# A change to a kernel

A Trainium2 kernel in raw Bass. Each change is traced through the code before it is run; then its result is given, and at the end why.

## The inputs

From the reference program:

~~~python
D_MODEL = 1024
BATCH = 1
SEQ = 1024
DEPTH = 1
DEC_BATCH = 8
DEC_SEQ = 16
PAST_LEN = 128
CHUNK = 64
N_META = 16
QBLOCK = 128
H_A = 4
DK_A = 32
DV_A = 64
GATE_RANK = 16
GATE_TAU = 16.0
H_B = 4
DH_B = 64
CONV_W = 4
H_C = 8
HKV_C = 2
DH_C = 64
H_IDX = 4
D_IDX = 32
TOPK_KEYS = 256
N_EXPERTS = 16
N_GROUPS = 4
TOPK_GROUPS = 1
TOP_K = 2
D_EXPERT = 256
W_A = H_A * DV_A
W_B = H_B * DH_B
W_C = H_C * DH_C
D_MIX = W_A + W_B + W_C
LN_EPS = 1e-5
ALPHA = (2 * DEPTH) ** 0.25
BETA = (8 * DEPTH) ** -0.25
_SPLITS = (
    ('a_q', H_A * DK_A), ('a_k', H_A * DK_A), ('a_v', W_A), ('a_g', GATE_RANK), ('a_r', W_A),
    ('b_qk', 2 * W_B), ('b_v', W_B), ('b_i', H_B), ('b_f', H_B), ('b_o', W_B),
    ('c_q', W_C), ('c_k', HKV_C * DH_C), ('c_v', HKV_C * DH_C),
    ('c_qi', H_IDX * D_IDX), ('c_w', H_IDX), ('c_ki', D_IDX),
)
D_IN = sum(n for _, n in _SPLITS)
kernel_name = 'hybrid_gla_mlstm_dsa_moe_stream_step'
~~~

The reference program's inputs, by name, type and shape:

~~~text
x_prompt: float32 [1, 1024, 1024]
x_sample: float32 [8, 16, 1024]
cache_k: float32 [1, 8, 128, 2, 64]
cache_v: float32 [1, 8, 128, 2, 64]
cache_kidx: float32 [1, 8, 128, 32]
state_gla: float32 [1, 8, 4, 32, 64]
state_mlstm_c: float32 [1, 8, 4, 64, 64]
state_mlstm_n: float32 [1, 8, 4, 64]
state_mlstm_m: float32 [1, 8, 4]
state_conv: float32 [1, 8, 3, 512]
meta_tokens: float32 [16, 1024]
ln_in_g: float32 [1024]
ln_in_b: float32 [1024]
w_in: float32 [1, 1024, 2748]
b_in: float32 [1, 2748]
w_gla_gate: float32 [1, 16, 128]
b_gla_gate: float32 [1, 128]
g_gla_norm: float32 [1, 256]
conv_w: float32 [1, 4, 512]
conv_b: float32 [1, 512]
b_forget: float32 [1, 4]
g_mlstm_norm: float32 [1, 256]
w_out: float32 [1, 1024, 1024]
ln1_g: float32 [1, 1024]
ln1_b: float32 [1, 1024]
w_router: float32 [1024, 16]
b_router: float32 [16]
w_gate: float32 [1, 16, 1024, 256]
w_up: float32 [1, 16, 1024, 256]
w_down: float32 [1, 16, 256, 1024]
ln2_g: float32 [1, 1024]
ln2_b: float32 [1, 1024]
~~~

## The kernel

This version passes the check below. Parts that the changes do not touch are left out, as marked.

~~~python
from contextlib import ExitStack
import concourse.bass as bass
import numpy as np
from concourse import mybir
F32 = mybir.dt.float32
I32 = mybir.dt.int32
U32 = mybir.dt.uint32
BF16 = mybir.dt.bfloat16
ALU = mybir.AluOpType
ACT = mybir.ActivationFunctionType
AX = mybir.AxisListType
ds = bass.ds
P = 128
D = 1024
KD = D // P
SEQ, NSEQ, SLEN, META = 1024, 8, 16, 16
NT = SEQ // P
# ... lines 18 to 21 left out
ALL = TOK + META
PROMPT = META + SEQ
PAST = 128
# ... lines 25 to 28 left out
TOPK_P, TOPK_S = 256, (PAST + SLEN) // 4
# ... lines 30 to 35 left out
TINY = float(np.finfo(np.float32).tiny)
# ... lines 37 to 39 left out
F_QI, F_KI, F_AQ, F_AK, F_BQ, F_BK, F_CQ, F_CK = 0, 1, 2, 3, 4, 6, 8, 12
FM = 13
UNIT = 64
# ... lines 43 to 58 left out
    def link(self, ins):
        self.k += 1
        ins.then_inc(self.sem, 1)
        self.eng.wait_ge(self.sem, self.base + self.k)
# ... lines 63 to 90 left out
def phase_norm_in(nc, m, d):
    with ExitStack() as ctx:
# ... lines 93 to 105 left out
        last = slice(2 * TG, 3 * TG)
# ... lines 107 to 204 left out
            def _(pe):
                def turn(t):
                    rows = rows_of(t)
                    pe.wait_ge(normal_ready, t + 1)
                    for b in range(2):
                        if t >= 2:
                            pe.wait_ge((low_copied, high_copied)[b], t - 1)
                        for k in range(4):
                            mm = nc.tensor.transpose(pT[2 * (t % 2) + b][:, k, 0:rows], x[0:rows, t, (4 * b + k) * P:(4 * b + k + 1) * P],
                                                     cols(m, "ident")[0:rows, 0:rows])
                        mm.then_inc(turned, 1)
                def tokens(t):
                    if t == 0:
                        pe.wait_ge(wtm_last_in, 32)
                    pe.wait_ge(low_copied, t + 1)
                    pe.wait_ge(high_copied, t + 1)
                    if t >= 4:
                        pe.wait_ge(tm_done, t - 3)
                    for k in range(KD):
                        mm = nc.tensor.matmul(pK[t % 4][:, 0:TG], m.hT[:, k, place(t):place(t) + P], m.wtm[:, k, last],
                                              start=k == 0, stop=k == KD - 1)
                    mm.then_inc(tm_ready, 1)
                pe.wait_ge(consts_in, 16)
                turn(0)
                for t in range(1, TT + 1):
                    turn(t)
                    tokens(t - 1)
SK = 2 * P
NK = [META + P * (t + 1) for t in range(NT)] + [SK]
KEY_AT = [sum(NK[:t]) for t in range(TT + 1)]
LATE = (NT - 2, NT - 1)
EXTRA = 4
SCORE_AT = [sum(NK[s] for s in range(t) if (s in LATE) == (t in LATE)) for t in range(TT)] + [
    sum(NK[t] for t in range(TT) if t not in LATE) + EXTRA]
def spans_of(n):
    parts = -(-n // 512)
    width = -(-n // parts // 16) * 16
    return [(a, min(a + width, n)) for a in range(0, n, width)]
def key_spans(t):
    return spans_of(NK[t]) if t < NT else [(0, SK)]
def q_cols(t):
    return slice(META + P * t, META + P * t + P)
def score_of(m, score, t, a, b):
    buf = m.late_score if t in LATE else score
    return buf[:, SCORE_AT[t] + a:SCORE_AT[t] + b]
def key_bias(nc, own, m, t, taken):
    N, at = NK[t], KEY_AT[t]
    if taken is None:
        own.link(nc.vector.memset(m.bias[:, at:at + N], 0.0))
    else:
        own.link(nc.vector.tensor_scalar(m.bias[:, at:at + N], taken, TAKEN, NEG, ALU.not_equal, ALU.mult))
    if t < NT:
        own.link(nc.vector.memset(m.bias[0:64, at + N - 64:at + N], NEG))
    else:
        own.link(nc.vector.tensor_tensor(m.bias[:, at + P:at + N], m.bias[:, at + P:at + N], cols(m, "otherseq"), ALU.add))
def rows_to(sp, m, d, name, landed):
    c, width = {"k": (CK, 128), "v": (CV, 128), "kidx": (CI, DI)}[name]
    out = d["p_" + name]
    sp.dma_start(out[0:META, :], m.tm[0:META, MT, c:c + width]).then_inc(landed, 16)
    sp.dma_start(out[META:PROMPT, :].rearrange("(j p) c -> p j c", p=P), m.tm[:, 0:NT, c:c + width]).then_inc(landed, 16)
    sp.dma_start(d["s_" + name], m.tm[:, SAMPLE, c:c + width]).then_inc(landed, 16)
def phase_project(nc, m, d):
    with ExitStack() as ctx:
        sem = Semaphores(nc, "p2_")
        sem.made += [m.wtm_in, m.normal_out]
        m.bias = m.at("key_bias", [P, KEY_AT[TT]], m.END - TT * 1024 - BIAS_BYTES, BF16)
        al = Bump(m, "p2_", m.SCR, m.END - TT * 1024 - BIAS_BYTES)
        al.o += 2 * KD * P * 4
        w, score = m.wfm, al("score", [P, SCORE_AT[TT]])
        hist, up, wc = al("hist", [P, 4, NSEQ, 3]), al("up", [P, NSEQ, SLEN + 3]), al("wc", [P, 4, 5])
        last_p, last_s = al("last_p", [P, 4, 3]), al("last_s", [P, 4, NSEQ, 3])
        both = Bump(m, "p2_", al.o, al.o + 8192)
        relu = al("relu", [P, 4, 512])
        acc, part = both("acc", [P, ALL]), both("part", [P, PROMPT // 2 + P])
        al = Bump(m, "p2_", m.END - TT * 1024, m.END)
        m.late_score = al("late_score", [P, sum(NK[t] for t in LATE)])
        late_spare = al("late_spare", [P, NK[1]])
        bfm, top, one = cols(m, "bfm"), al("top", [P, 8]), al("one", [P, 1])
        chosen = [t for t in range(NT) if NK[t] > TOPK_P]
        cnt, need = al("cnt", [P, len(chosen)]), al("need", [P, len(chosen)])
        best, trial, step = (al(n, [P, len(chosen)], I32) for n in ("best", "trial", "step"))
        by_act = [(i, t) for i, t in enumerate(chosen) if t in LATE]
        by_dve = [(i, t) for i, t in enumerate(chosen) if t not in LATE]
        signs, low = al("signs", [P, len(by_act)]), al("low", [P, len(chosen)])
        al = Bump(m, "p2_", m.own_o, m.HTO)
        qiz, kiC = al("qiz", [P, NSEQ, P]), al("kiC", [P, NSEQ, P])
        ps = [ctx.enter_context(nc.psum_tensor(f"p2_{i}", [P, 512], F32)) for i in range(6)]
        w_in = [sem("w_in0"), sem("w_in1")]
        (ki_copied, kiC_in, fm_ready, fm_copied, tm_ready, tm_copied, bias_added, zeroed, qiz_ready,
         raw_ready, relu_ready, relu_used, dve_own, round_own, conv_in, pool_own, acc_ready, silu_ready, keys_scaled, conv_out, rows_ready, rows_copied,
         trial_ready, signs_ready) = (sem(n) for n in (
            "ki_copied kiC_in fm_ready fm_copied tm_ready tm_copied bias_added zeroed qiz_ready "
            "raw_ready relu_ready relu_used dve_own round_own conv_in pool_own acc_ready silu_ready keys_scaled conv_out rows_ready rows_copied "
            "trial_ready signs_ready").split())
        spans = [(0, 512), (512, 1024), (1024, ALL)]
        i_rows = lambda h: slice(DI * h, DI * h + DI)
        QUARTER = ALL // HI
        quarter = lambda j: slice(QUARTER * j, QUARTER * j + QUARTER)
        n_relu = HI * sum(len(key_spans(t)) for t in range(TT))
        others = [(t, g) for t in range(TT) for g in range(2)]
        order = []
        for t in range(TT):
            fill = 1 if t in (3, 5, 6, 7) else 0
            order += [("scores", t, 0)] + [("tokens", *x) for x in others[:fill]]
            others = others[fill:]
        order += [("tokens", MT, 0)] + [("tokens", *x) for x in others]
        groups = [(t, g) for kind, t, g in order if kind == "tokens"]
        uses = [("features", i) for i in range(6)]
        for kind, t, g in order:
            for i in range(HI * len(key_spans(t)) if kind == "scores" else 1):
                uses.append((kind, sum(1 for x in uses if x[0] == kind)))
        bank = {x: ps[i % 6] for i, x in enumerate(uses)}
        rows_of = lambda t: META if t == MT else P
        ctx.enter_context(sem)
        with nc.Block() as block:
            @block.sync
            def _(sp):
                sp.dma_start(kiC[:, :, :], d["kiT_cache"]).then_inc(kiC_in, 16)
                sp.wait_ge(m.normal_out, 16 * TT)
                sp.dma_start(hist[:, :, :, :], d["conv_hist"]).then_inc(conv_in, 16)
                sp.dma_start(wc[:, :, :], d["conv_wb"]).then_inc(conv_in, 16)
                with sp.Fori(1, FM // 2) as r:
                    for u in range(2):
                        sp.wait_ge(fm_ready, 6 * r + (3 * u - 3))
                        sp.dma_start(w[:, u, :, :], d["w_fm"][2 * r + u, :, :, :]).then_inc(w_in[u], 16)
                sp.wait_ge(fm_ready, 3 * FM - 6)
                sp.dma_start(w[:, 0, :, :], d["w_fm"][FM - 1, :, :, :]).then_inc(w_in[0], 16)
                sp.wait_ge(bias_added, len(groups))
                rows_to(sp, m, d, "v", m.rows_out)
                sp.wait_ge(acc_ready, 4)
                sp.dma_start(d["p_conv"].rearrange("c p j -> p c j"), last_p[:, :, :]).then_inc(conv_out, 16)
                sp.dma_start(d["s_conv"].rearrange("c p i j -> p c i j"), last_s[:, :, :, :]).then_inc(conv_out, 16)
                sp.wait_ge(conv_out, 32)
            @block.gpsimd
            def _(pool):
                nc.gpsimd.memset(qiz[:, :, :], 0.0).then_inc(zeroed, 1)
                pool.wait_ge(zeroed, 1)
                pool.wait_ge(fm_copied, 3)
                nc.gpsimd.tensor_copy(bass.AP(qiz, 0, [[NSEQ * P, P], [P + SLEN, NSEQ], [1, SLEN]]),
                                      m.fm[:, F_QI, PROMPT:ALL].rearrange("p (i t) -> p i t", t=SLEN)).then_inc(qiz_ready, 1)
                for n, (t, g) in enumerate(groups):
                    rows, c = rows_of(t), slice(g * TG, (g + 1) * TG) if t < MT else slice(0, TP)
                    pool.wait_ge(tm_copied, n + 1)
                    nc.gpsimd.tensor_tensor(m.tm[0:rows, t, c], m.tm[0:rows, t, c], m.btm[0:rows, c], ALU.add).then_inc(bias_added, 1)
                pool.wait_ge(conv_in, 32)
                pool.wait_ge(relu_used, n_relu)
                own = Chain(pool, pool_own)
                g = nc.gpsimd
                for c in range(4):
                    pool.wait_ge(fm_copied, 3 * (F_BQ + c) + 3)
                    if c:
                        pool.wait_ge(silu_ready, c)
                    u = m.fm[:, F_BQ + c, :]
                    us = u[:, PROMPT:ALL].rearrange("p (i t) -> p i t", i=NSEQ)
                    accs = acc[:, PROMPT:ALL].rearrange("p (i t) -> p i t", i=NSEQ)
                    tap = lambda j: wc[:, c, j:j + 1]
                    g.tensor_copy(last_p[:, c, :], u[:, PROMPT - 3:PROMPT])
                    g.tensor_copy(last_s[:, c, :, :], us[:, :, SLEN - 3:SLEN])
                    g.tensor_copy(up[:, :, 0:3], hist[:, c, :, :])
                    own.link(g.tensor_copy(up[:, :, 3:SLEN + 3], us))
                    g.tensor_scalar(acc[:, 0:PROMPT], u[:, 0:PROMPT], tap(3), tap(4), ALU.mult, ALU.add)
                    own.link(g.tensor_scalar(accs, up[:, :, 3:SLEN + 3], tap(3), tap(4), ALU.mult, ALU.add))
                    half = PROMPT // 2
                    parts = part[:, half:half + P].rearrange("p (i t) -> p i t", i=NSEQ)
                    for j in range(1, 4):
                        for x, y in ((j, half), (half, PROMPT)):
# ... lines 371 to 378 left out
            def _(pe):
                def tile(r, u, free):
                    if r:
                        pe.wait_ge(w_in[u], 16 * r)
                    for c, (a, b) in enumerate(spans):
# ... lines 384 to 446 left out
                for t in range(TT + 1):
                    if t >= 6:
                        pe.wait_ge(rows_copied, t - 5)
                    rows, stream = (P, q_cols(t)) if t < MT else (META, slice(0, META))
# ... lines 451 to 454 left out
            def _(act):
# ... lines 456 to 493 left out
                            n_raw += 1
                copies = [("tokens", n) for n in range(n_tm, len(groups))] + [("features", n) for n in range(6, 3 * FM)]
                done = 0
                def copy_to(last):
                    nonlocal done
                    while done < last:
                        kind, n = copies[done]
                        done += 1
                        if kind == "tokens":
                            token_copy(n)
                            continue
                        k, c = n // 3, n % 3
                        if c == 0 and k > F_BK and k % 2:
                            silu((k - F_BK - 1) // 2)
                        feature_copy(k, c)
                def silu(c):
                    act.wait_ge(acc_ready, c + 1)
                    nc.scalar.activation(m.fm[:, F_BQ + c, :], acc[:, :], ACT.Silu).then_inc(silu_ready, 1)
                for b in range(32):
                    act.wait_ge(trial_ready, b + 1)
                    for n, (i, t) in enumerate(by_act):
                        nc.scalar.activation(m.bias[:, KEY_AT[t]:KEY_AT[t] + NK[t]], score_of(m, score, t, 0, NK[t]), ACT.Sign, scale=-1.0,
                                             bias=trial[:, i:i + 1].bitcast(F32), accum_out=signs[:, n:n + 1]).then_inc(signs_ready, 1)
                    copy_to(3 * (b + 1) // 4)
                copy_to(len(groups) + 4)
                act.wait_ge(bias_added, len(groups))
                nc.scalar.activation(m.tm[:, 0:TT, AR:AR + 256], m.tm[:, 0:TT, AR:AR + 256], ACT.Silu)
                nc.scalar.activation(m.tm[:, 0:TT, BO:BO + 256], m.tm[:, 0:TT, BO:BO + 256], ACT.Sigmoid)
                copy_to(len(copies))
                silu(3)
                for t in range(TT + 1):
                    act.wait_ge(rows_ready, t + 1)
                    nc.scalar.copy(m.tm[0:rows_of(t), t, CK:CK + P + DI], ps[t % 6][0:rows_of(t), 0:P + DI]).then_inc(rows_copied, 1)
            @block.vector
            def _(dve):
                own = Chain(dve, dve_own)
                n_raw = 0
                def scores(t):
                    nonlocal n_raw
                    for a, b in key_spans(t):
                        for h in range(HI):
                            n_raw += 1
                            dve.wait_ge(relu_ready, n_raw)
                            r, out = relu[:, (n_raw - 1) % 4, 0:b - a], score_of(m, score, t, a, b)
                            if h == 0:
                                ins = nc.vector.tensor_scalar(out, r, m.tm[:, t, CW + h:CW + h + 1], None, ALU.mult)
                            else:
                                ins = nc.vector.scalar_tensor_tensor(out, r, m.tm[:, t, CW + h:CW + h + 1], out, ALU.mult, ALU.add)
                            ins.then_inc(relu_used, 1)
                            dve.wait_ge(relu_used, n_raw)
                    if t < NT:
                        own.link(nc.vector.memset(score_of(m, score, t, NK[t] - 64, NK[t])[0:64], NEG))
                    else:
                        own.link(nc.vector.memset(score[:, SCORE_AT[NT] + SK:SCORE_AT[TT]], 3e38))
                        new = score_of(m, score, NT, P, SK)
                        own.link(nc.vector.tensor_tensor(new, new, cols(m, "otherseq"), ALU.add))
                def count(limit, i, t, op=ALU.is_ge):
                    at = KEY_AT[t]
                    return nc.vector.tensor_scalar(m.bias[:, at:at + NK[t]], score_of(m, score, t, 0, NK[t]), limit, 0.0, op, ALU.add,
                                                   accum_out=cnt[:, i:i + 1])
                def enough(b, scale):
                    ins = nc.vector.tensor_scalar(step[:, 0:len(by_dve)], cnt[:, 0:len(by_dve)], float(TOPK_P), scale, ALU.is_ge, ALU.mult)
                    dve.wait_ge(signs_ready, len(by_act) * (b + 1))
                    for n, (i, t) in enumerate(by_act):
                        ins = nc.vector.tensor_scalar(step[:, i:i + 1], signs[:, n:n + 1], float(NK[t] - 2 * TOPK_P), scale, ALU.is_le, ALU.mult)
                    own.link(ins)
                def bit_search():
                    nc.vector.memset(trial[:, :], 0).then_inc(trial_ready, 1)
                    for i, t in by_dve:
                        ins = count(0.0, i, t)
                    own.link(ins)
                    enough(0, 1.0)
                    own.link(nc.vector.tensor_scalar(best[:, :], step[:, :], 1.0, None, ALU.subtract))
                    for b in range(31):
                        bit = cols(m, "bits")[:, b:b + 1].bitcast(I32)
                        nc.vector.tensor_tensor(trial[:, :], best[:, :], over(bit, [P, len(chosen)]), ALU.bitwise_xor).then_inc(trial_ready, 1)
                        dve.wait_ge(trial_ready, b + 2)
                        for i, t in by_dve:
                            ins = count(trial[:, i:i + 1].bitcast(F32), i, t)
                        own.link(ins)
                        enough(b + 1, float(1 << (30 - b)))
                        own.link(nc.vector.tensor_tensor(best[:, :], best[:, :], step[:, :], ALU.bitwise_xor))
                def settle():
                    a, z = by_act[0][0], by_act[-1][0] + 1
                    v, size = best[:, a:z].bitcast(F32), low[:, a:z]
                    own.link(nc.vector.scalar_tensor_tensor(size, v, -1.0, v, ALU.mult, ALU.max))
                    own.link(nc.vector.scalar_tensor_tensor(v, size, TINY, v, ALU.is_ge, ALU.mult))
                    for i, t in by_act:
                        x, tmp = score_of(m, score, t, 0, NK[t]), place_of(t)
                        count(best[:, i:i + 1].bitcast(F32), i, t, ALU.is_gt)
                        own.link(nc.vector.tensor_scalar(tmp, x, best[:, i:i + 1].bitcast(F32), 3e38, ALU.is_le, ALU.mult))
                        own.link(nc.vector.tensor_tensor_reduce(tmp, tmp, x, 1.0, 3e38, ALU.add, ALU.min, low[:, i:i + 1]))
                    own.link(nc.vector.scalar_tensor_tensor(size, cnt[:, a:z], float(TOPK_P), size, ALU.is_ge, ALU.mult))
                    own.link(nc.vector.scalar_tensor_tensor(v, cnt[:, a:z], float(TOPK_P), v, ALU.is_lt, ALU.mult))
# ... lines 588 to 600 stand in the diff
                        own.link(nc.vector.tensor_tensor_scan(tmp, over(one[:, 0:1], [P, N]), tie, 0.0, ALU.mult, ALU.add))
                        own.link(nc.vector.scalar_tensor_tensor(tmp, tmp, need[:, i:i + 1], tie, ALU.is_le, ALU.mult))
                        own.link(nc.vector.scalar_tensor_tensor(tmp, x, limit(i), tmp, ALU.is_gt, ALU.add))
                        own.link(nc.vector.tensor_scalar(tie, tmp, 0.0, NEG, ALU.is_equal, ALU.mult))
                        own.link(nc.vector.memset(m.bias[0:64, at + N - 64:at + N], NEG))
                def sample_keys():
                    src = score_of(m, score, NT, 0, SK + EXTRA)
                    for k in range((TOPK_S + EXTRA) // 8):
                        own.link(nc.vector.max(top[:, :], src))
                        own.link(nc.vector.match_replace(src, top[:, :], src, TAKEN))
                    key_bias(nc, own, m, NT, src[:, 0:SK])
                dve.wait_ge(fm_ready, 6)
                for j in range(2, HI):
                    for i in range(HI):
                        ins = nc.vector.tensor_scalar(m.fm[i_rows(i), F_KI, quarter(j)], ps[3][i_rows(j), 0:QUARTER],
                                                      bfm[i_rows(i), F_KI:F_KI + 1], None, ALU.add)
                ins.then_inc(ki_copied, 1)
                for t in range(TT):
                    scores(t)
                own.link(nc.vector.memset(one[:, :], 1.0))
# ... lines 621 to 628 stand in the diff
def phase_recurrent(nc, m, d):
    with ExitStack() as ctx:
        sem = Semaphores(nc, "p4_")
        sem.made += [m.rows_out]
        VE = DVA + 1
        NS, S_AT = 17, 16
        al = Bump(m, "p4_", m.HTO, m.CO)
        cum, z, soft, keep = (al(n, [P, ALL]) for n in ("cum", "z", "soft", "keep"))
        W, attm = al("W", [P, 2, 2, 2, P]), al("attm", [P, 2, HA, P])
        ex, opd = al("ex", [P, 2, 4, P]), al("opd", [P, 2, 4, P])
        S, C = al("S", [P, 256]), al("C", [P, 2, VE])
        gvz = Bump(m, "p4_", m.HTO + 2 * ALL * 4, m.HTO + 4 * ALL * 4)("gvz", [P, NSEQ, 256])
        al = Bump(m, "p4_", m.FMO, m.FMO + F_AQ * ALL * 4)
        S0, C0 = al("S0", [P, NSEQ, DVA]), al("C0", [P, 2, NSEQ, VE])
        kdT, kw, nlast = al("kdT", [P, 2, P]), al("kw", [P, 2, 256]), al("nlast", [P, 2, NSEQ])
        m.C0, m.nlast, m.states_out = C0, nlast, nc.alloc_semaphore("p6_states_out")
        al = Bump(m, "p4_", m.SCR, m.END - TT * 1024 - BIAS_BYTES)
        qbd = m.at("p4_qbd", [P, 2, HA, P], al.o)
        agT, gqz, mqz, mvz = al("agT", [RANK, ALL]), al("gqz", [P, NSEQ, P]), al("mqz", [P, 2, NSEQ, P]), al("mvz", [P, NSEQ, HB * VE])
        wg, bg, bf = al("wg", [RANK, P]), al("bg", [P, 1]), al("bf", [P, HB])
        tot, den, ones = al("tot", [P, 2, 2, VE]), al("den", [P, 2, 2]), al("ones", [P, P])
        fx, lf, gate, M = (al(n, [P, NS, HB]) for n in ("fx", "lf", "gate", "M"))
        arg, ms = al("arg", [P, 4, NS, HB]), al("ms", [P, 2, HB])
        xr, drop, local = al("xr", [P, P]), al("drop", [P, P]), al("local", [P, 2 * P])
        em, Me, drop2 = al("em", [P, HB, 9]), al("Me", [P, HB, 9]), al("drop2", [P, HB, 9])
        m0r, m0t = al("m0r", [P, NSEQ]), al("m0t", [P, HB])
        slb = al("slb", [P, 2, 16])
        mids, exm, kdm, rel_s, last_s = al("mids", [P, 3, NT + 1]), al("exm", [P, META]), al("kdm", [P, META]), al("rel_s", [P, P]), al("last_s", [P, P])
        kdTm, kwm = al("kdTm", [META, P]), al("kwm", [META, 256])
        MID, NEGM, CUM, LAST = range(4)
        QM, KE, KD_, QC = range(4)
        bk = ctx.enter_context(nc.psum_tensor("p4_b", [P, 8, 512], F32))
        gA, gO = (lambda h: bk[:, 0, P * h:P * h + P]), (lambda h: bk[:, 1, DVA * h:DVA * h + DVA])
        gK, gS, gS_AT = bk[:, 2, 0:P], bk[:, 2, P:P + 256], P
        mA = lambda e, p: bk[:, 3 + e, P * p:P * p + P]
        mI = lambda e, p: bk[:, 3 + e, 256 + VE * p:256 + VE * p + VE]
        pM = bk[:, 5, :].rearrange("p (h t) -> p h t", h=HB)
        mN, mC = (lambda e, p: bk[:, 6, VE * (2 * e + p):VE * (2 * e + p) + VE]), bk[:, 6, 260:260 + 2 * VE]
        mK = bk[:, 7, 0:256]
        p_cum, p_turn, p_back, p_dec = bk[:, 7, 256:324], bk[0:68, 7, 0:P], bk[:, 7, P:P + 108], bk[:, 7, 324:356]
        (par_in, f_in, m0_in, s0_in, c0_in, out, dve_own, act_own, pool_own, a_turned, aT_copied, z_ready, keep_ready, zeroed, mqz_ready,
         mvz_ready, gvz_ready, drop_ready, s_zeroed, pe_own) = (sem(n) for n in (
            "par_in f_in m0_in s0_in c0_in out dve_own act_own pool_own a_turned aT_copied z_ready keep_ready zeroed mqz_ready "
            "mvz_ready gvz_ready drop_ready s_zeroed pe_own").split())
        fx_ready, sp_ready, soft_ready, lf_ready, cum_ready, gate_ready, gate_turned, local_ready, back_ready, arg_ready, gates_ready, dec_ready, slb_ready, slb_exp = (
            sem(n) for n in "fx_ready sp_ready soft_ready lf_ready cum_ready gate_ready gate_turned local_ready back_ready arg_ready gates_ready dec_ready slb_ready slb_exp".split())
        scanned, exps_ready, kd_ready, qbd_ready, oper_ready, att_ready, attm_ready, kdT_ready, kdT_copied, g_inter, o_ready, o_copied, g_upd, g_state, g_done = (
            sem(n) for n in "scanned exps_ready kd_ready qbd_ready oper_ready att_ready attm_ready kdT_ready kdT_copied g_inter o_ready o_copied g_upd g_state g_done".split())
        max_ready, diff_ready, qk_ready, kT_ready, w_ready, kw_ready, pm_ready, m_inter, num_ready, m_upd, m_state, m_done, tot_ready, n_copied = (
            sem(n) for n in "max_ready diff_ready qk_ready kT_ready w_ready kw_ready pm_ready m_inter num_ready m_upd m_state m_done tot_ready n_copied".split())
        spans = [(0, 512), (512, 1024), (1024, ALL)]
        prompt = lambda ap: ap[:, META:PROMPT].rearrange("p (j t) -> p j t", t=P)
        sample = lambda ap: ap[:, PROMPT:ALL].rearrange("p (i t) -> p i t", t=SLEN)
        AQ, AK = m.fm[:, F_AQ, :], m.fm[:, F_AK, :]
        slot = lambda t: t + 1 if t < NT else S_AT
        g_rows = lambda h: slice(DKA * h, DKA * h + DKA)
        m_rows = lambda e: slice(64 * e, 64 * e + 64)
        bq, bk_ = (lambda e, p, c: m.fm[m_rows(e), F_BQ + p, c]), (lambda e, p, c: m.fm[m_rows(e), F_BK + p, c])
        v_a = lambda t, h, rows=P: m.tm[0:rows, t, AV + DVA * h:AV + DVA * h + DVA]
        v_b = lambda t, e, p, rows=P: m.tm[0:rows, t, BV + VE * (2 * p + e):BV + VE * (2 * p + e) + VE]
        by_parity = lambda ap: ap.rearrange("a (p e) -> a e p", e=2)
        every_two = [(p, e) for p in range(2) for e in range(2)]
        ctx.enter_context(sem)
        with nc.Block() as block:
            @block.sync
            def _(sp):
                sp.dma_start(bf[:, :], d["b_forget"].partition_broadcast(P)).then_inc(f_in, 16)
                sp.dma_start(wg[:, :], d["w_gla_gate"]).then_inc(par_in, 16)
                sp.dma_start(bg[:, :], d["b_gla_gate"]).then_inc(par_in, 16)
                sp.dma_start(m0r[64:64 + HB, :], d["m0"]).then_inc(m0_in, 16)
                sp.dma_start(m0t[:, :], d["m0_tokens"]).then_inc(m0_in, 16)
                sp.dma_start(S0[:, :, :], d["gla_state"]).then_inc(s0_in, 16)
                sp.dma_start(C0[:, :, :, :], d["mlstm_state"]).then_inc(c0_in, 16)
                rows_to(sp, m, d, "k", m.rows_out)
                rows_to(sp, m, d, "kidx", m.rows_out)
                n = 0
                def put(dst, src):
                    nonlocal n
                    n += 1
                    sp.dma_start(dst, src).then_inc(out, 16)
# ... lines 709 to 945 left out
            def _(act):
# ... lines 947 to 959 left out
                for c, (a, b) in enumerate(spans):
# ... lines 961 to 1021 left out
            def _(pe):
# ... lines 1023 to 1025 left out
                for j in range(3):
                    for i, t in enumerate(range(4 * j, min(4 * j + 4, TT))):
# ... lines 1028 to 1033 left out
                for c, (a, b) in enumerate(spans):
# ... lines 1035 to 1100 left out
                def cell_keys(t):
                    rows, src = (P, q_cols(t)) if t >= 0 else (META, slice(0, META))
# ... lines 1103 to 1173 left out
def phase_dsa(nc, m, d):
    with ExitStack() as ctx:
# ... lines 1176 to 1200 left out
        kv_rows = lambda h: slice(64 * (h // GQ), 64 * (h // GQ) + 64)
# ... lines 1202 to 1205 left out
        tiles = list(dict.fromkeys(t for t, j in pairs))
# ... lines 1207 to 1211 left out
        slab = {x: n for n, x in enumerate(slabs)}
        masked_at = {x: n + 1 for n, x in enumerate((p, s, i) for p in range(NP) for s, i in consumed(p))}
# ... lines 1214 to 1219 left out
        with nc.Block() as block:
# ... lines 1221 to 1235 left out
            def _(pool):
# ... lines 1237 to 1246 left out
                for n, t in enumerate(tiles):
# ... lines 1248 to 1269 left out
            def _(dve):
# ... lines 1271 to 1276 left out
                def output(p):
                    t, j = pairs[p]
                    dve.wait_ge(o_ready, p + 1)
                    dve.wait_ge(centred, tiles.index(t) + 1)
# ... lines 1281 to 1368 left out
            def _(pe):
                def logit_products(p):
# ... lines 1371 to 1374 left out
                    for s, (a, b) in enumerate(key_spans(t)):
# ... lines 1376 to 1390 left out
                def turn(g):
# ... lines 1392 to 1394 left out
                    for k in range(n_groups(t)):
# ... lines 1396 to 1401 left out
                        for j, (a, _) in enumerate(part):
                            mm = nc.tensor.transpose(pP[n % 2][0:rows, j, :], logit[:, g % 4, a:a + rows], cols(m, "ident"))
                        mm.then_inc(turned, 1)
                def values(p):
# ... lines 1406 to 1416 left out
                    if t == NT:
# ... lines 1418 to 1420 left out
                        for c in range(NSEQ):
                            own = slice(SLEN * c, SLEN * c + SLEN)
# ... lines 1423 to 1425 left out
                    else:
                        for j, (a, n) in enumerate(bl):
# ... lines 1428 to 1440 left out
def phase_out_route(nc, m, d):
    with ExitStack() as ctx:
        sem = Semaphores(nc, "p7_")
        late = Bump(m, "p7_", m.FMO, m.FMO + F_AQ * ALL * 4)("w_late", [P, KD - 6, D])
        w = lambda k: (m.w_out0[:, k, :] if k < 2 else m.w_out2[:, k - 2, :] if k < 6 else late[:, k - 6, :])
# ... lines 1446 to 1452 left out
        part = lambda k: slice(AR * (k // 2) + P * (k % 2), AR * (k // 2) + P * (k % 2) + P)
# ... lines 1454 to 1461 left out
        s, sb, both, pos, before = (T16(n) for n in ("s", "sb", "both", "pos", "before"))
# ... lines 1463 to 1492 left out
        with nc.Block() as block:
            @block.sync
            def _(sp):
                sp.dma_start(gb0[:, :, :], d["ln_in_gb"].partition_broadcast(P)).then_inc(gb0_in, 16)
                sp.dma_start(h0[:, 0, :], m.h0_dram[0:P, :]).then_inc(h0_in[0], 16)
                sp.dma_start(late[:, :, :], d["w_out"][:, 6:KD, :]).then_inc(late_in, 16)
# ... lines 1499 to 1554 left out
            def _(dve):
# ... lines 1556 to 1558 left out
                def moments(t):
                    u = t % 3
                    dve.wait_ge(h0_ready, t + 1)
                    for b in range(2):
                        half = slice(512 * b, 512 * b + 512)
# ... lines 1564 to 1632 left out
                L(V.tensor_scalar(bound[:, :], cols(m, "slotid")[:, 0:SLOTS], float(P), None, ALU.mult))
                L(V.tensor_scalar(row1[:, :], cols(m, "rowid"), 1.0, None, ALU.add))
                for j in range(2):
                    L(V.tensor_scalar(pads[:, :].rearrange("p (s j) -> p s j", j=2)[:, :, j], over(cols(m, "rowid")[:, j:j + 1], [P, SLOTS // 2]),
                                      float(TOK + 1), None, ALU.add))
# ... lines 1638 to 1659 left out
                L(V.scalar_tensor_tensor(pos[:, :, :], over(start[:, :].unsqueeze(1), [P, TT, NE]), float(UNIT), pos[:, :, :],
# ... lines 1661 to 1664 left out
                L(V.tensor_tensor(past128[:, :, :, :], over(slotf[:, :, :].unsqueeze(3), by_slot),
                                  over(bound[:, :].unsqueeze(1).unsqueeze(1), by_slot), ALU.is_ge))
# ... lines 1667 to 1670 left out
                L(V.tensor_scalar(tile_of[:, :, :], tile_of[:, :, :], -float(P), float(P), ALU.mult, ALU.add))
# ... lines 1672 to 1678 left out
                L(V.tensor_scalar(eidf[:, :], eidf[:, :], float(NE - 1), None, ALU.min))
                half = lambda ap, j: ap[:, :].rearrange("p (s j) -> p s j", j=COLS)[:, :, j]
                L(V.tensor_copy(m.high_e[:, :], half(eidf, 1)))
                for c in range(RING, NE, RING):
                    L(V.tensor_scalar(past[:, :], eidf[:, :], float(c), -float(RING), ALU.is_ge, ALU.mult))
# ... lines 1684 to 1686 left out
                L(V.tensor_scalar(rows_to[:, :], cum[:, :], float(UNIT), None, ALU.mult))
# ... lines 1688 to 1691 left out
                L(V.tensor_scalar(past[:, 0:SLOTS // 2], cols(m, "slotid")[:, 0:SLOTS // 2], 2.0, rows_to[:, NE - 1:NE], ALU.mult, ALU.is_lt))
# ... lines 1693 to 1696 left out
                L(V.scalar_tensor_tensor(spare[:, :], p2[:, 0:SLOTS], 0.5, pads[:, :], ALU.is_lt, ALU.mult))
# ... lines 1698 to 1741 left out
            def _(pe):
                def turn(t):
                    if t:
                        pe.wait_ge(yT_copied, t)
                    for i, k in enumerate(MAJOR):
# ... lines 1747 to 1811 left out
def phase_moe(nc, m, d):
    with ExitStack() as ctx:
# ... lines 1814 to 1838 left out
        low, high = slice(0, UNIT), slice(UNIT, P)
        ctx.enter_context(sem)
        with nc.Block() as block:
# ... lines 1842 to 2028 left out
            def _(pe):
# ... lines 2030 to 2037 left out
                def up(r, u, later):
# ... lines 2039 to 2044 left out
                    for k in range(KD):
                        nc.tensor.matmul(pG[u][low, :], xT[:, u, k, low], wgu[:, ds(slot, 1), k, :].rearrange("p a n -> p (a n)"),
# ... lines 2047 to 2057 left out
                def down(r, u, first=False):
# ... lines 2059 to 2064 left out
                    for b in range(2):
                        part = slice(512 * b, 512 * b + 512)
                        for k in range(2):
                            nc.tensor.matmul(pY[low, b, :], heT[:, u, k, low], wd[:, ds(slot, 1), k, part].rearrange("p a n -> p (a n)"),
# ... lines 2069 to 2137 left out
def lay_out(q):
# ... lines 2139 to 2162 left out
    o["consts"][:, slice(*CONSTS["bfm"])] = bf.reshape(FM, P).T
# ... lines 2164 to 2215 left out
~~~

## The check

Each version is built for the chip and then run in the instruction-level simulator with its race detector on. The run must end, and the outputs must be finite and agree with the reference within bounds. A version can fail by a data race, a semaphore race, a deadlock, NaN or inf, wrong values, a read of memory that it has not written, or a refusal by the build. The simulator fills memory that was never written with NaN and refuses most reads of bytes that still belong to an earlier tile.

## Change 1, to the kernel above

~~~diff
--- before.py
+++ after.py
@@ -588,13 +588,13 @@
                     own.link(nc.vector.tensor_tensor(v, v, size, ALU.add))
                 def place_of(t):
                     return late_spare[:, 0:NK[t]] if t == 1 else score[:, 0:NK[t]]
-                def first_ties():
+                def first_ties(tiles):
                     limit = lambda i: best[:, i:i + 1].bitcast(F32)
-                    for i, t in enumerate(chosen):
+                    for i, t in tiles:
                         ins = count(limit(i), i, t, ALU.is_gt)
                     own.link(ins)
                     own.link(nc.vector.tensor_scalar(need[:, :], cnt[:, :], -1.0, float(TOPK_P), ALU.mult, ALU.add))
-                    for i, t in enumerate(chosen):
+                    for i, t in tiles:
                         at, N = KEY_AT[t], NK[t]
                         tie, x, tmp = m.bias[:, at:at + N], score_of(m, score, t, 0, N), place_of(t)
                         own.link(nc.vector.tensor_scalar(tie, x, limit(i), None, ALU.is_equal))
@@ -621,8 +621,9 @@
                 key_bias(nc, own, m, 0, None)
                 bit_search()
                 sample_keys()
+                first_ties(by_dve)
                 settle()
-                first_ties()
+                first_ties(by_act)
                 for c in range(2):
                     dve.wait_ge(silu_ready, 3 + c)
                     nc.vector.tensor_scalar(m.fm[:, F_BK + c, :], m.fm[:, F_BK + c, :], DHB ** -0.5, None, ALU.mult).then_inc(keys_scaled, 1)
~~~

### Trace

1. Hunk one gives `first_ties` a parameter `tiles`; its count loop and tie loop run over it. The line `need[:, :]` from `cnt[:, :]` keeps full width. Hunk two calls `first_ties(by_dve)` before `settle()` and `first_ties(by_act)` after it. Buffers touched are `cnt`, `need`, `best`, `low`, `one`, `score`, `m.late_score`, `late_spare` and `m.bias`. No PSUM bank changes; the only semaphore is `dve_own`, through `own.link`.

2. Sizes. NK is 144, 272, 400, 528, 656, 784, 912, 1040, then 256. `chosen` is tiles 1 to 7, so `cnt` and `need` have 7 columns. `by_dve` is (0,1) to (4,5); `by_act` is (5,6), (6,7). In `score`, tiles 0 to 5 start at 0, 144, 416, 816, 1344 and 2000, and the sample tile at 2784. Tiles 6 and 7 lie in `m.late_score` at 0 and 912.

3. Does the scratch of the first call destroy scores still needed? Tile 1 uses `late_spare`, 272 wide. Tile 2 writes `score[:, 0:400]` and reads 416:816. Tile 3 writes 0:528 and reads from 816; tile 4 writes 0:656 and reads from 1344; tile 5 writes 0:784 and reads from 2000. Each write covers only tiles already finished, and all five counts precede the loop. This closes.

4. Does `settle` now damage anything? Tile 6 writes `score[:, 0:912]` and tile 7 writes 0:1040. These ranges hold tiles 0 to 2 and part of tile 3. In the old order that happened before their final counts; now their masks already stand in `m.bias`. `sample_keys()` has finished with its region too, and starts at 2784. The new order is the safer one for these bytes.

5. Are limits ready when each call reads them? `bit_search()` ends with a linked XOR over all of `best`, so columns 0 to 4 are final. `settle` changes only `best[:, 5:7]`, its last add is linked, and `first_ties(by_act)` comes after. Its `low[:, a:z]` is also columns 5 to 6. Order on the Vector queue alone would not make a result visible, but `link` waits on `dve_own` each time.

6. The counts, column by column. During the search, `count` runs `for i, t in by_dve`, so `accum_out=cnt[:, i:i + 1]` writes columns 0 to 4, on the first trip, on b=15 and on b=30 alike. `enough` reads `cnt[:, 0:len(by_dve)]`, that is 0:5, and takes tiles 6 and 7 from `signs[:, n:n + 1]`. No write reaches `cnt[:, 5:7]` in this search. `key_bias`, `scores` and `sample_keys` do not name `cnt`.

7. At `first_ties(by_dve)` the count loop again fills columns 0 to 4. Then `tensor_scalar(need[:, :], cnt[:, :], -1.0, float(TOPK_P), ...)` reads all 7. Columns 5 and 6 get their first writes from the `ALU.is_gt` counts in `settle()`, one call later. Before the change, both `settle` and a full count loop preceded this read. So two columns are read before any writer under that name.

8. Could older bytes hide this? `cnt` is carved near `m.END`: after 7808 bytes of late scores, 1088 of spare, 32 of `top` and 32 of `one` with its padding, it starts at byte 8960 of 9216; columns 5 and 6 are bytes 8980 to 8988. Whether the first phase wrote that address is in omitted lines. The printed lines show no writer. If an earlier tensor left data there, the value would be harmless to the result.

9. Does the stale result travel on? `need[:, 5:7]` is not used in the first tie loop, which takes `need[:, i:i + 1]` for i=0 to 4. The second call recomputes all of `need`, and columns 0 to 4 of `cnt` still hold their final counts. Final masks would be right; the fault is the read itself.

10. ScalarE neighbours: its Sign instructions write late-tile `m.bias`, and the last `enough` waits for `signs_ready` at 2·32=64 before `settle` writes there. The later waits on `silu_ready` keep their counts. No race or cycle appears.

11. Weighing: data order, scratch and semaphores hold, and values would come out right. The one fault is the full-width read of `cnt[:, 5:7]` ahead of its first writer, on every schedule. The forecast is a stop on a read of unwritten memory, with the uncertainty that omitted earlier lines may have filled those bytes.

Verdict before the run: it reads memory that it has not written, or goes out of bounds (chance of passing: 36 in 100).

### Result

The version read memory that it had not written, or went out of bounds.

~~~text
RuntimeError: Attempt to read data for sbuf tensor p2_cnt_636 (id: 31) accessed memory that's partially uninitialized
~~~

## Trying a fix

Step 7 found it. The message's `p2_cnt` is the tensor `cnt`, and "partially uninitialized" fits its split: columns 0 to 4 are written by the counts over `by_dve`, columns 5 and 6 are not. The full-width line for `need` must cover only the columns of `tiles`.

~~~diff
--- before.py
+++ after.py
@@ -594,5 +594,6 @@
                         ins = count(limit(i), i, t, ALU.is_gt)
                     own.link(ins)
-                    own.link(nc.vector.tensor_scalar(need[:, :], cnt[:, :], -1.0, float(TOPK_P), ALU.mult, ALU.add))
+                    first, end = tiles[0][0], tiles[-1][0] + 1
+                    own.link(nc.vector.tensor_scalar(need[:, first:end], cnt[:, first:end], -1.0, float(TOPK_P), ALU.mult, ALU.add))
                     for i, t in tiles:
                         at, N = KEY_AT[t], NK[t]
~~~

The first call now reads `cnt[:, 0:5]` and the second `cnt[:, 5:7]`, each just filled by its own linked counts. Both tile lists are contiguous, and each tie loop uses only those columns of `need`. `settle` reads `cnt[:, a:z]` after writing both columns. No semaphore count or space total moves. The remaining risk is a fault in the reordered scratch that the early stop hid; the traced ranges show none, so a pass is likely. Chance of passing: 93 in 100.

The patched version passed the check.

The run confirms that no unwritten column is read any more and that the outputs agree with the reference; the patched version was not run on a chip. The patch cures the fault by removing the early read of columns 5 and 6. It adds no wait and gives up no part of the change, since both calls keep their places. The printed code has no other full-width read of `cnt`.

## Why change 1 failed

The deciding rule is the check's own: a version can fail by a read of memory that it has not written, whether or not the value is used. In the original kernel the `need` line was protected because `settle()` and a count over all of `chosen` came before it.

By the code, a chip would get right values here. The stale `need[:, 5:7]` is used by no tie loop of the first call, and the second call rewrites it after real counts.

The trace in hindsight. The forecast made before the run was right. Step 7 decided it, resting on step 6, which found no writer of `cnt[:, 5:7]` during the search; both hold. Step 8 rested on left-out lines: its byte positions depend on how `Bump` pads, and it left open whether an earlier tensor had filled the bytes. The message settles that doubt, since part of the read was uninitialized. Step 9 says that the final masks would be right; the code supports this, but the failing version stopped before it could show them. The trace named no second fault, and the patched version showed none.

To carry over. When a helper is changed to work on a subset of tiles and is called earlier, check that each full-width read left inside it covers only columns already written at that call.
